# A change to a kernel

A Trainium2 kernel in Tile. Each change is traced through the code before it is run; then its result is given, and at the end why.

## The inputs

From the reference program:

~~~python
D_MODEL = 1024
BATCH = 1
SEQ = 2048
DEPTH = 1
MIX_WIDTH = D_MODEL
FOURIER_WIDTH = MIX_WIDTH // 2
FOURIER_GROUPS = 8
FOURIER_GROUP_DIM = FOURIER_WIDTH // FOURIER_GROUPS
HYENA_WIDTH = MIX_WIDTH - FOURIER_WIDTH
HYENA_ORDER = 2
SHORT_CONV = 3
POS_BANDS = 16
POS_EMB_DIM = 1 + 2 * POS_BANDS
FILTER_HIDDEN = 64
FILTER_INNER_LAYERS = 2
N_DIRECTIONS = 2
IN_WIDTH = FOURIER_WIDTH + (HYENA_ORDER + 1) * HYENA_WIDTH
D_FF = 4 * D_MODEL
DECAY_TARGET = 1e-2
FAST_DECAY_PCT = 0.3
SLOW_DECAY_PCT = 1.5
MAX_DECAY = math.log(DECAY_TARGET) / FAST_DECAY_PCT
MIN_DECAY = math.log(DECAY_TARGET) / SLOW_DECAY_PCT
EPS = 1e-5
kernel_name = 'hybrid_fnet_hyena_parallel_block'
_drawn_inputs = setup_inputs
def setup_inputs(seed: int = 0) -> dict:
    key = jax.random.key(seed)
    ks = jax.random.split(key, 20)
    f32 = jnp.float32
    def nrm(k, shape, scale):
        return jax.random.normal(k, shape, f32) * scale
    def gain(k, shape):
        return 1.0 + 0.02 * jax.random.normal(k, shape, f32)
    return {
        'x': jax.random.normal(ks[0], (BATCH, SEQ, D_MODEL), f32),
        'g_mix': gain(ks[1], (DEPTH, D_MODEL)),
        'w_in': nrm(ks[2], (DEPTH, D_MODEL, IN_WIDTH), D_MODEL ** -0.5),
        'conv_w': nrm(ks[3], (DEPTH, SHORT_CONV, (HYENA_ORDER + 1) * HYENA_WIDTH), SHORT_CONV ** -0.5),
        'conv_b': nrm(ks[4], (DEPTH, (HYENA_ORDER + 1) * HYENA_WIDTH), 0.01),
        'filt_w0': nrm(ks[5], (DEPTH, POS_EMB_DIM, FILTER_HIDDEN), POS_EMB_DIM ** -0.5),
        'filt_b0': nrm(ks[6], (DEPTH, FILTER_HIDDEN), 0.1),
        'filt_w_inner': nrm(ks[7], (DEPTH, FILTER_INNER_LAYERS, FILTER_HIDDEN, FILTER_HIDDEN), FILTER_HIDDEN ** -0.5),
        'filt_b_inner': nrm(ks[8], (DEPTH, FILTER_INNER_LAYERS, FILTER_HIDDEN), 0.1),
        'filt_freq': gain(ks[9], (DEPTH, FILTER_HIDDEN)),
        'filt_w_out': nrm(ks[10], (DEPTH, FILTER_HIDDEN, HYENA_ORDER * N_DIRECTIONS * HYENA_WIDTH), FILTER_HIDDEN ** -0.5),
        'long_d': nrm(ks[11], (DEPTH, HYENA_ORDER, HYENA_WIDTH), 0.1),
        'g_fourier': gain(ks[12], (DEPTH, FOURIER_WIDTH)),
        'g_hyena': gain(ks[13], (DEPTH, HYENA_WIDTH)),
        'w_out': nrm(ks[14], (DEPTH, MIX_WIDTH, D_MODEL), MIX_WIDTH ** -0.5),
        'g_mlp': gain(ks[15], (DEPTH, D_MODEL)),
        'w_fc1': nrm(ks[16], (DEPTH, D_MODEL, D_FF), D_MODEL ** -0.5),
        'w_fc2': nrm(ks[17], (DEPTH, D_FF, D_MODEL), D_FF ** -0.5),
        'g_final': gain(ks[18], (D_MODEL,)),
    }
def setup_inputs(seed=0):
    import zlib
    import numpy as np
    out = dict(_drawn_inputs(seed))
    spreads = {}
    factors = {'g_fourier': 5.386, 'g_hyena': 5.459, 'g_mlp': 3.789, 'g_final': 2.909}
    for name, (base, spread) in spreads.items():
        noise = np.random.default_rng([zlib.crc32(name.encode()), seed]).standard_normal(out[name].shape)
        drawn = base * np.exp(spread * noise) if base else spread * noise
        out[name] = __import__('jax').numpy.asarray(drawn.astype(out[name].dtype))
    for name, factor in factors.items():
        out[name] = (out[name] * factor).astype(out[name].dtype)
    return out
~~~

## The kernel

This version passes the check below. Parts that the changes do not touch are left out, as marked.

~~~python
import math
from contextlib import ExitStack
import numpy as np
import concourse.bass as bass
import concourse.tile as tile
from concourse import mybir
from concourse._compat import with_exitstack
F32 = mybir.dt.float32
FR = mybir.dt.float32r
BF16 = mybir.dt.bfloat16
AF = mybir.ActivationFunctionType
ALU = mybir.AluOpType
EPS = 1e-5
MAX_DECAY = math.log(1e-2) / 0.3
MIN_DECAY = math.log(1e-2) / 1.5
TAU = 2.0 * math.pi
MAGIC = 1.5 * 2.0**23
TAU_PARTS = (6.28125, 0.0019350051879882812, 3.019916e-07)
PI_IN = 3.1415925
def _tables():
    f32, f64 = np.float32, np.float64
    tau = 2.0 * np.pi
    T = {}
# ... lines 24 to 50 left out
    for sp in range(2):
# ... lines 52 to 85 left out
    FF = np.zeros((64, 2, 17, 2, 2, 64), f64)
# ... lines 87 to 91 left out
    R = np.zeros((2, 64, 128), f64)
# ... lines 93 to 102 left out
def _fourier_order():
    order = []
    for b in range(2):
        gs = range(4 * b, 4 * b + 4)
        order += [64 * g + k for g in gs for k in range(1, 32)]
        order += [64 * g + k for c in (gs[:2], gs[2:]) for k in (0, 32) for g in c]
        order += [64 * g + 64 - k for g in gs for k in range(1, 32)]
    return order
P = 128
NT = 16
ORDER = ("m1", "m2", "m6", "m5", "m7", "m3", "m4")
@with_exitstack
def hybrid_block(ctx: ExitStack, tc: tile.TileContext, A, out):
    nc = tc.nc
    DRAM, PSUM = bass.MemoryType.DRAM, bass.MemoryType.PSUM
    dram = ctx.enter_context(tc.tile_pool(name="dram", bufs=1, space=DRAM))
    def scratch(name, shape):
        return dram.tile(shape, F32, tag=name, name=name)
# ... lines 121 to 131 left out
    cpool = ctx.enter_context(tc.tile_pool(name="cpool", bufs=1))
    ps = ctx.enter_context(tc.tile_pool(name="ps", bufs=2, space=PSUM))
    small = ctx.enter_context(tc.tile_pool(name="small", bufs=8))
    def pool(name, side="left"):
        return tc.tile_pool(name=name, bufs=1, side=side, reuse_waits="tile")
    def pa(nm):
        return ps.tile([P, 512], F32, tag="a", name=nm, bufs=8)
    def load(pl, tag, shape, src, bufs=1):
        t = pl.tile(shape, F32, tag=tag, name=tag, bufs=bufs)
        nc.sync.dma_start(t, src)
        return t
    ident = load(cpool, "ident", [P, P], A["ident"])
    gmix = load(cpool, "gmix", [P, 8], A["g_mix"])
    ones = cpool.tile([P, P], F32, tag="ones", name="ones")
    nc.vector.memset(ones, 1.0)
    def split(hi, lo, src, scale=None, eng=None):
        if scale is None:
            nc.scalar.copy(hi, src)
            (eng or nc.vector).tensor_sub(lo, src, hi)
        else:
            nc.scalar.mul(hi, src, scale)
            nc.vector.scalar_tensor_tensor(out=lo, in0=src, scalar=scale, in1=hi, op0=ALU.mult, op1=ALU.subtract)
    def mm3(o, lh, ll, rh, rl, start, stop, more=False):
        nc.tensor.matmul(o, lhsT=lh, rhs=rh, start=start, stop=False, skip_group_check=more)
        nc.tensor.matmul(o, lhsT=lh, rhs=rl, start=False, stop=False, skip_group_check=more)
        nc.tensor.matmul(o, lhsT=ll, rhs=rh, start=False, stop=stop, skip_group_check=more)
    def rsqrt(v, pl, nm, keep=None):
        s, r = (pl.tile(list(v.shape), F32, tag=f"{a}_{nm}", name=f"{a}_{nm}") for a in ("sq", "rc"))
        q = pl.tile(list(v.shape), F32, tag=f"nw_{nm}{keep or ''}", name=f"nw_{nm}", bufs=keep)
# ... lines 161 to 172 left out
    def rms(src, width, junk, nm, keep=None):
        ssq = small.tile([P, 1], F32, tag="ssq", name=f"ssq_{nm}")
        nc.scalar.activation(junk, src, AF.Square, accum_out=ssq)
        v = small.tile([P, 1], F32, tag="var", name=f"v_{nm}")
        nc.vector.tensor_scalar(out=v, in0=ssq, scalar1=1.0 / width, scalar2=EPS, op0=ALU.mult, op1=ALU.add)
        return rsqrt(v, small, "s", keep)
    def transposed(src, nm):
        for b in (0, 4):
            pt = pa(f"pt_{nm}")
            for k in range(4):
                nc.tensor.transpose(pt[:, 128 * k : 128 * k + 128], src[:, 128 * (b + k) : 128 * (b + k) + 128], ident)
            yield b, pt.rearrange("p (k t) -> p k t", k=4)
    x_t = A["x"].rearrange("(p t) d -> p t d", t=NT)
    def fourier_weights(wp):
# ... lines 187 to 189 left out
        for k in range(9):
            if k < 8:
# ... lines 192 to 195 left out
                wt[k] = wp.tile([P, 4, 128], F32, tag="wt", name="wt", bufs=2)
                nc.scalar.copy(wt[k], p.rearrange("p (c d) -> p c d", c=4))
            if k:
# ... lines 199 to 201 left out
                wr = wp.tile([P, 512], F32, tag="wr", name="wr", bufs=2)
# ... lines 203 to 205 left out
    def filter_hidden(fh):
# ... lines 207 to 210 left out
        for half in range(2):
            cur = {}
            for layer in range(3):
                for q in (2 * half, 2 * half + 1):
# ... lines 215 to 218 left out
                    a = fh.tile([P, 512], F32, tag="arg", name="arg", bufs=2)
                    nc.vector.tensor_scalar(out=a, in0=p, scalar1=fb[:, layer : layer + 1], scalar2=fb[:, 3:4], op0=ALU.add, op1=ALU.mult)
                    n = fh.tile([P, 512], F32, tag="turn", name="turn")
# ... lines 222 to 226 left out
                    if layer < 2:
                        cur[q] = fh.tile([P, 512], F32, tag="hid", name="hid", bufs=2)
# ... lines 229 to 231 left out
                    emb = fh.tile([P, 8, P], F32, tag="emb", name="emb", bufs=2)
# ... lines 233 to 239 left out
    def weights_in(wp, sets, stage):
        w = {}
        for h, s in enumerate(sets):
            src = wfd if s < 0 else A["w_in"][:, (1536, 512, 1024)[s] : (1536, 512, 1024)[s] + 512]
            for k in range(8):
                hi, lo = (wp.tile([P, 512], FR, tag=f"{n}{h}{k}", name=f"{n}{h}{k}") for n in ("wh", "wl"))
                pl, tag, bufs = stage[(8 * h + k) % len(stage)]
                if tag != "xt":
                    t = pl.tile([P, 512], F32, tag=tag, name="st", bufs=bufs)
                    nc.sync.dma_start(t, src[128 * k : 128 * k + 128, :])
                elif k % 2 == 0:
                    two = pl.tile([P, 2, 512], F32, tag=tag, name="st2", bufs=bufs)
# ... lines 252 to 261 left out
    def project(ip, fx, cps, sets, uf):
# ... lines 263 to 265 left out
        def fetch(i):
            if uf is None and i < NT:
                t = order[i]
                xts[t] = fx.tile([P, 1024], F32, tag="xt", name="xt", bufs=2)
                for c in (slice(0, 512), slice(512, 1024)) if i == 0 else (slice(0, 1024),):
                    nc.sync.dma_start(xts[t][:, c], x_t[:, t, c])
        def norm(t, xt):
            junk = xt if t == 15 else ip.tile([P, 1024], BF16, tag="junk", name="junk")
            rx[t] = rms(xt, 1024, junk, "x", NT)
        def front(t):
            xh = ip.tile([P, 8, P], FR, tag="xh", name="xh", bufs=2)
            xl = ip.tile([P, 8, P], FR, tag="xl", name="xl", bufs=2)
            xc = ip.tile([P, 8, P], F32, tag="xc", name="xc", bufs=2)
# ... lines 279 to 290 left out
        def convolve(t, h, s, p, r):
            cp, cw = cps[h], cws[s]
            def term(j, tag, bufs):
                m = cp.tile([P, 512], F32, tag=f"{tag}_{h}", name=tag, bufs=bufs)
                nc.vector.scalar_tensor_tensor(out=m, in0=p, scalar=r, in1=cw[:, j, :], op0=ALU.mult, op1=ALU.mult)
                return m
            def neighbour(j, d):
                full = cp.tile([P, 512], F32, tag=f"m2_{h}", name="full")
                nc.scalar.mul(full, p, r)
                m = cp.tile([P, 512], F32, tag=f"nb{j}_{h}", name="nb")
# ... lines 301 to 309 left out
            def finish(acc, m, tt):
                nc.vector.tensor_add(acc, acc, m)
                nc.sync.dma_start(gd[s][:, tt, :], acc)
# ... lines 313 to 335 left out
        after = [[i + 1] if h == 0 and i < 15 else [] for i, h in parts]
        if uf is not None:
            after[1:3] = [], [2]
        for at, (i, h) in enumerate(parts):
# ... lines 340 to 366 left out
            if at % 2:
                yield
    def turned(dst, c, src):
        nc.vector.transpose(dst.rearrange("p c f e -> p c e f")[:, 8 * c : 8 * c + 8], src)
    def fourier(fp, uf, e1f, ffs):
        groups = [(0,)] + [(f, f + 1) for f in range(1, 17, 2)]
        G = fp.tile([P, 128, 32, 2], F32, tag="Gf", name="Gf")
# ... lines 374 to 379 left out
        def rows(i):
            n, p = len(groups[i]), pa("pf2")
            neg = fp.tile([P, 2, P], F32, tag="neg", name="neg", bufs=2)[:, 0:n]
# ... lines 383 to 398 left out
            sb = fp.tile([P, 2, 2, 62], F32, tag="sb", name="sb", bufs=2)[:, 0:n]
            nc.scalar.copy(sb, v[:, :, 132:256].rearrange("p s (c j) -> p s c j", c=2))
            row = fp.tile([P, 2, 388], F32, tag="row", name="row", bufs=2)[:, 0:n]
            def part(c, w):
                return row[:, :, c : c + 2 * w].rearrange("p s (c j) -> p s c j", c=2)
# ... lines 404 to 412 left out
    def filters(ctx, tp, fx, fp, gp, zp, zzs, norms, emb, wo, e1k, f2, dk8, tabs):
        e1h, e1l = (fp.tile([P, P], FR, tag=n, name=n) for n in ("e1h", "e1l"))
        split(e1h, e1l, e1k)
        longd = fp.tile([P, 8], F32, tag="longd", name="longd")
# ... lines 417 to 419 left out
        class Unit:
            def __init__(self, ct, n):
                self.ct, self.n = ct, n
            def generate(self, q):
                if q == 0:
                    i = units.index(self)
                    if i in (1, 4):
                        k = zp.tile([P, 2, 8, 32, 16], FR, tag="zz", name="k")
                        self.k = [k[:, j] for j in range(2)]
                    else:
                        self.k = [(sp if i in (2, 5, 7) else fp).tile([P, 8, 32, 16], FR, tag=n, name=n) for n in ("kh", "kl")]
                    self.acc = fp.tile([P, 4, 128], F32, tag="acc", name="acc", bufs=2)
                if q % 2 == 0:
                    k = 4 * units.index(self) + q // 2
                    for j in (range(8, 12) if k == 8 else (k + 3,) if k > 8 else (k,)):
                        decay(j)
                    self.dec = decs.pop(k)
                dec = self.dec[:, 4 * (q % 2) : 4 * (q % 2) + 4, :]
                p = pa("pk")
                for i in range(4):
                    nc.tensor.matmul(
                        p[:, 128 * i : 128 * i + 128], lhsT=emb[:, 4 * q + i, :], rhs=wo[:, self.n, 128 * self.ct : 128 * self.ct + 128], start=True, stop=True
                    )
                k4 = fp.tile([P, 4, 128], F32, tag="kt", name="kt", bufs=2)
                nc.vector.tensor_mul(k4, p.rearrange("p (l c) -> p l c", l=4), dec)
                if q == 0:
                    self.k0 = fp.tile([1, 128], F32, tag="k0", name="k0", bufs=2)
                    nc.vector.tensor_copy(self.k0, k4[0:1, 0, :])
                hi, lo = (t.rearrange("p c l j -> p l c j")[:, 4 * q : 4 * q + 4] for t in self.k)
                split(hi, lo, k4.rearrange("p l (c j) -> p l c j", c=8), None, nc.gpsimd if q % 2 and self is not units[7] else nc.vector)
                if q == 0:
                    nc.scalar.square(self.acc, k4)
                else:
                    sq = fp.tile([P, 4, 128], F32, tag="sqr", name="sqr", bufs=2)
# ... lines 454 to 458 left out
            def normalise(self):
                i = units.index(self)
                p = pa("psum_k")
                nc.tensor.matmul(p[:, 0:1], lhsT=self.acc[:, 0, :], rhs=ones[:, 0:1], start=True, stop=True)
                v = fp.tile([P, 1], F32, tag="vk", name="vk", bufs=2)
                nc.vector.tensor_scalar(out=v, in0=p[:, 0:1], scalar1=EPS, scalar2=None, op0=ALU.add)
                self.sc = rsqrt(v, fp, "k", 8)
                self.dk = fp.tile([P, 1], F32, tag="dk", name="dk", bufs=2)
                nc.vector.tensor_scalar(out=self.dk, in0=v, scalar1=self.sc, scalar2=longd[:, i : i + 1], op0=ALU.mult, op1=ALU.mult)
                if self.n:
                    both = fp.tile([P, 1], F32, tag="both", name="both", bufs=2)
                    nc.vector.tensor_scalar(out=both, in0=self.sc, scalar1=units[i - 4].sc, scalar2=None, op0=ALU.mult)
                    self.diag = fp.tile([P, 128], F32, tag="diag", name="diag")
                    nc.scalar.mul(self.diag, ident, both)
            def skip(self):
                p = pa("pdk")[0:1, 0:128]
                nc.tensor.matmul(p, lhsT=self.dk, rhs=ident, start=True, stop=False)
                nc.tensor.matmul(p, lhsT=ones[0:1, 0:1], rhs=self.k0, start=False, stop=True)
                hi, lo = (t[0:1, :, 0, :] for t in self.k)
                k0 = p.rearrange("p (c j) -> p c j", c=8)
                nc.scalar.copy(hi, k0)
                nc.vector.tensor_sub(lo, k0, hi)
                if self.n:
                    p = pa("pdiag")
                    nc.tensor.matmul(p[:, 0:128], lhsT=ones, rhs=self.diag, start=True, stop=True)
                    nc.scalar.copy(norms[:, self.ct], p[:, 0:128])
            def scale(self, q, eng):
                z = zzs[0][:, 4 * q : 4 * q + 4, 128 * self.ct : 128 * self.ct + 128]
                eng.tensor_mul(z, z, norms[:, self.ct : self.ct + 1, :].broadcast_to([P, 4, 128]))
            def stage1(self, c):
                if c == 0 and self is units[7]:
                    self.G = fp.tile([P, 64, 32, 2], F32, tag="kh", name="Gk")
                elif c == 0:
                    self.G = gp.tile([P, 64, 32, 2], F32, tag="Gk", name="Gk")
                p = pa("pk1")
                mm3(p, e1h, e1l, self.k[0][:, c], self.k[1][:, c], True, True)
                turned(self.G, c, p.rearrange("p (l c e) -> p c e l", c=8, e=2))
            def stage2(self, q):
                p = pa("pk2")
                for j in range(4):
                    nc.tensor.matmul(p[:, 128 * j : 128 * j + 128], lhsT=f2[:, 4 * q + j, :], rhs=self.G[:, :, 4 * q + j], start=True, stop=True)
                if q % 2 == 0:
                    self.ks = sp.tile([P, 8, 128], F32, tag="ks", name="ks", bufs=3)
                nc.scalar.copy(self.ks[:, 4 * (q % 2) : 4 * (q % 2) + 4, :], p.rearrange("p (f c) -> p f c", f=4))
                if q % 2:
                    dst = kd[self.ct][self.n].rearrange("h p s x -> (p s) h x")[:, :, 512 * q - 512 : 512 * q + 512]
                    nc.sync.dma_start(dst, self.ks.rearrange("p (h f) c -> p h (f c)", h=1).broadcast_to([P, 2, 1024]))
        units = [Unit(ct, n) for n in range(2) for ct in range(4)]
        decs = {}
        def decay(k):
            if k < 32:
                u, q = units[k // 4], 8 * (k % 4)
                pl, tag = (fx, "xt") if k >= 8 and k % 2 else (fp, "dec")
                decs[k] = pl.tile([P, 8, 128], F32, tag=tag, name="dec", bufs=2)
                nc.sync.dma_start(decs[k], A["decay"][u.ct][:, q : q + 8, :])
        for u in units[:2]:
            for q in range(8):
# ... lines 516 to 520 left out
                yield
        sp = ctx.enter_context(pool("spectra", "right"))
        GENERATE = [(3, 5, 7, 7, 9, 11, 13, 15)] * 5 + [(7, 8, 9, 10, 11, 12, 13, 15)]
        LOAD = {(5, 0): 0, (5, 8): 1, (6, 0): 2, (6, 8): 3}
        SCALE = {(6, 5): 0, (6, 6): 1, (6, 8): 2, (6, 9): 3, (6, 10): 4, (6, 11): 5, (7, 10): 6, (7, 12): 7}
        LAST = ((), (), (), (), (), (0, 1, 2), (3, 4, 5), (6, 7))
        for i, u in enumerate(units):
            new = units[i + 1] if i < 7 else None
            def others(step):
# ... lines 530 to 533 left out
                if (i, step) == (6, 5):
                    tabs.append(tp.tile([P, 32, P], F32, tag="emb", name="f2h"))
                    for f in range(0, 32, 8):
                        nc.sync.dma_start(tabs[0][:, f : f + 8], A["f2"][:, f : f + 8])
                if (i, step) in LOAD:
                    cs = slice(128 * LOAD[i, step], 128 * LOAD[i, step] + 128)
                    if not zzs:
                        zzs.append(zp.tile([P, NT, 512], F32, tag="zz", name="zz"))
# ... lines 542 to 561 left out
    def hyena(hp, wp, rp, zz, e1, b1, f2, a2, work):
        def big(nm):
            return (rp if nm == "W" else wp).tile([P, 64, 32, 2], F32, tag=nm, name=nm, bufs=1 if nm == "W" else 2)
        class Block:
            def __init__(self, n, ct):
                self.n, self.ct = n, ct
                self.cs = slice(128 * ct, 128 * ct + 128)
                self.y, self.ahead = {}, {}
            def load(self):
                self.xg = hp.tile([P, NT, 128], F32, tag="xg", name="xg", bufs=2)
                nc.sync.dma_start(self.xg, gd[1 + self.n][:, :, self.cs])
            def spectrum(self, q):
                if self is blocks[7] and q > 3:
                    if q == 4:
                        self.room = rp.tile([P, 4, 2, 4, 128], F32, tag="W", name="ks4")
                    ks = self.room[:, q - 4]
                else:
                    ks = hp.tile([P, 2, 4, 128], F32, tag="ks", name="ks", bufs=4)
                src = kd[self.ct][self.n].rearrange("h p s x -> (h p) s x")[:, :, 512 * q : 512 * q + 512]
                nc.sync.dma_start(ks.rearrange("p s f c -> p s (f c)"), src)
                if q == 0:
                    nc.scalar.copy(ks[64:65, 0, 0, :], ks[64:65, 1, 0, :])
                    for h in (0, 64):
                        nc.gpsimd.memset(ks[h : h + 1, 1, 0, :], 0.0)
                return ks
            def first(self, c):
                if c == 0:
                    self.G = big("G")
                p = pa("pz1")
                lo = 128 * self.ct + 16 * c
                for sp in range(2):
                    nc.tensor.matmul(p[:, 256 * sp : 256 * sp + 256], lhsT=e1[:, sp, :], rhs=zz[:, :, lo : lo + 16], start=True, stop=True)
                turned(self.G, c, p.rearrange("p (l c e) -> p c e l", c=8, e=2))
            def second(self, q):
                ks = self.ahead.pop(q) if q in self.ahead else self.spectrum(q)
                p = pa("pz2")
                for j in range(4):
                    nc.tensor.matmul(p[:, 128 * j : 128 * j + 128], lhsT=f2[:, 4 * q + j, :], rhs=self.G[:, :, 4 * q + j], start=True, stop=True)
                p3 = p.rearrange("p (f c) -> p f c", f=4)
                zs = hp.tile([P, 4, 128], F32, tag="zs", name="zs", bufs=4)
                nc.scalar.mul(zs[0:64], p3[64:128], -1.0)
                nc.scalar.copy(zs[64:128], p3[0:64])
                y = hp.tile([P, 4, 128], F32, tag="y", name="y", bufs=5)
                nc.vector.tensor_mul(y, p3, ks[:, 0])
                nc.gpsimd.tensor_mul(zs, zs, ks[:, 1])
                (nc.gpsimd if q in ((0, 1) if self is blocks[7] else (0, 1, 2, 3)) else nc.vector).tensor_add(y, y, zs)
                self.y[q] = y
            def inverse(self, q):
                if q == 0:
                    self.V = big("V")
                p = pa("pv")
                for j in range(4):
                    nc.tensor.matmul(p[:, 128 * j : 128 * j + 128], lhsT=a2[:, 4 * q + j, :], rhs=self.y[q][:, j, :], start=True, stop=True)
                nc.scalar.copy(self.V[:, :, 4 * q : 4 * q + 4].rearrange("p c f e -> p f c e"), p.rearrange("p (f c e) -> p f c e", f=4, e=2))
            def turn(self, c):
                if c == 0:
                    self.W = big("G" if self is blocks[6] else "W")
                turned(self.W, c, self.V.rearrange("p c f e -> p c e f")[:, 8 * c : 8 * c + 8])
            def gate(self, q):
                p = pa("pb")
                for sp in range(2):
                    h = slice(64 * sp, 64 * sp + 64)
                    rows = self.W[:, :, 16 * sp + 4 * q : 16 * sp + 4 * q + 4].rearrange("p c l e -> p l c e")
                    nc.tensor.matmul(p[h], lhsT=b1[:, h], rhs=rows, start=True, stop=True)
                nc.vector.tensor_mul(
                    zz[:, 4 * q : 4 * q + 4, self.cs], p.rearrange("p (t c) -> p t c", t=4), self.xg[:, 4 * q : 4 * q + 4, :]
                )
        LAG = 3
        TURNS = ((0,), (1,), (2, 3), (4, 5), (6, 7))
        LAST = ((0,), (1, 2), (3, 4), (5, 6), (7,))
        FIRSTS = ((0, 1), (2, 3), (4,), (5,), (6,), (7,), (), ())
        blocks = [Block(n, ct) for n in range(2) for ct in range(4)]
        for k in range(4):
            blocks[0].ahead[k] = blocks[0].spectrum(k)
            nc.sync.dma_start(a2[:, 8 * k : 8 * k + 8], A["a2"][:, 8 * k : 8 * k + 8])
        for c in range(8):
            blocks[0].first(c)
        for i in range(8):
            cur, old, older, new = (blocks[j] if 0 <= j < 8 else None for j in (i, i - 1, i - 2, i + 1))
            for q in range(8):
                if new and q == 7:
                    new.ahead[0] = new.spectrum(0)
                cur.second(q)
                if older and q == 1:
                    for k in range(4):
                        older.gate(k)
# ... lines 648 to 669 left out
                if new:
                    for c in FIRSTS[q]:
                        new.first(c)
        old, older = blocks[7], blocks[6]
        for q in range(8 - LAG, 8):
            old.inverse(q)
# ... lines 676 to 692 left out
    class Out:
        def __init__(self, wp, zp, zz, gy):
            self.wp, self.zp, self.zz, self.gy, self.w, self.begun = wp, zp, zz, gy, [], {}
            self.raw, self.r = {}, {}
        def load(self, hp, k):
            self.raw[k] = hp.tile([P, 2, 4, 128], F32, tag="ks", name="ost", bufs=4).rearrange("p s f c -> p (s f c)")
            nc.sync.dma_start(self.raw[k], A["w_out"][128 * k : 128 * k + 128, :])
        def weights(self, hp, k):
            if k not in self.raw:
                self.load(hp, k)
            if k % 2 == 0:
                n = "GVGV"[k // 2]
                self.pair = self.wp.tile([P, 32, 128], F32, tag=n, name=n, bufs=2).bitcast(FR).rearrange("p (n f) c -> p n (f c)", n=4)
            hi, lo = (self.pair[:, 2 * (k % 2) + j, :] for j in range(2))
            split(hi, lo, self.raw[k], self.gy[:, k : k + 1])
            self.w.append((hi, lo))
        def fourier_rows(self, t, pl, tag, bufs, late=None):
            yf = pl.tile([P, 4, P], F32, tag=tag, name="yf", bufs=bufs)
            if late is not None:
                nc.scalar.copy(yf[:, 0, 0:1], late)
            src = yfd.rearrange("(b q) f c -> q f b c", b=2)
            dst = yf.rearrange("p (b n) c -> p b (n c)", b=2)
            nc.sync.dma_start(dst[0:64], src[:, t, :, 0:256])
            nc.sync.dma_start(dst[64:128], src[:, 16 - t, :, 132:388] if t else src[:, 16, :, 0:256])
            return yf.rearrange("p n c -> p (n c)")
        def parts(self, yn, yh, yl, t=0):
            pt = pa("pt_y")
            for k in range(4):
                nc.tensor.transpose(pt[:, 128 * k : 128 * k + 128], yn[:, 128 * k : 128 * k + 128], turn if t else ident)
            split(yh, yl, pt.rearrange("p (k t) -> p k t", k=4))
            return yh, yl
        def norms(self, hp):
            for t in tokens[0:2]:
                junk = hp.tile([P, 512], BF16, tag="yjunk", name="yjunk")
                self.r[t] = rms(self.zz[:, t, :], 512, junk, "h")
        def multiply(self, p, parts, g, h):
            cols = slice(512 * h, 512 * h + 512)
            for k in range(4):
                w = self.w[4 * g + k]
                mm3(p, parts[0][:, k, :], parts[1][:, k, :], w[0][:, cols], w[1][:, cols], g == 0 and k == 0, g == 1 and k == 3)
        def ahead(self, hp, late):
# ... lines 734 to 737 left out
            for y in rows:
                junk = hp.tile([P, 512], BF16, tag="yjunk", name="yjunk")
                nc.scalar.mul(y, y, rms(y, 512, junk, "f"))
            yield
            for t, yn in zip(tokens, rows):
                fronts.append(self.parts(yn, *(hp.tile([P, 4, P], F32, tag="y", name=n, bufs=5).bitcast(FR) for n in ("yh", "yl")), t))
            yield
            for t, f in zip(tokens, fronts):
                self.begun[t] = [pa("po") for _ in range(2)]
                for h in range(2):
                    self.multiply(self.begun[t][h], f, 0, h)
                yield
    tokens = [8 * blk + j + 4 * h for blk in range(2) for j in range(4) for h in range(2)]
    def project_out(op, work, rp, b):
        quarter = [P, 4, P]
        for tag, shape, dt, bufs in (
# ... lines 754 to 760 left out
            ("es1", quarter, F32, 1),
            *((f"ea{h}{n}", quarter, FR, 1) for n in ("m1", "m2") for h in "hl"),
            ("oyn", [P, 512], F32, 2),
            ("oyf", quarter, F32, 2),
# ... lines 765 to 767 left out
        ):
            op.tile(shape, dt, tag=tag, name=tag, bufs=bufs)
        def front(t):
            r = []
            for g in range(2):
                if g == 0 and t in work.begun:
                    r.append(None)
                    continue
                y = work.zz[:, t, :] if g else work.fourier_rows(t, op, "oyf", 2)
                yn = op.tile([P, 512], F32, tag="oyn", name="oyn", bufs=2)
                yh, yl = (op.tile([P, 4, P], FR, tag=n, name=n, bufs=4) for n in ("oyh", "oyl"))
                nc.scalar.mul(yn, y, work.r[t] if g and t in work.r else rms(y, 512, yn, "fh"[g]))
                r.append(work.parts(yn, yh, yl, 0 if g else t))
            return r
        def back(t, f, z):
            xt = op.tile([P, 1024], F32, tag="oxt", name="oxt", bufs=2)
            nc.sync.dma_start(xt, x_t[:, t, :])
            x2 = op.tile([P, 1024], F32, tag="ox2", name="ox2", bufs=2)
            for h in range(2):
                if f:
                    p = pa("po")
                    work.multiply(p, f, 0, h)
                else:
# ... lines 791 to 796 left out
        def rows_up(x2, wait=()):
            hm = op.tile([P, 1024], F32, tag="hm", name="hm")
            r = rms(x2, 1024, hm, "m")
            nc.vector.scalar_tensor_tensor(out=hm, in0=x2, scalar=r, in1=gml, op0=ALU.mult, op1=ALU.mult)
            for t in wait:
                nc.scalar.copy(t[:, 0:4:2, 0:1], hm[:, 0:2].rearrange("p (k f) -> p k f", k=2))
            dst = op.tile([P, 8, P], F32, tag="raw", name="raw", bufs=3)
            for b, pt in transposed(hm, "m"):
                nc.scalar.copy(dst[:, b : b + 4], pt)
            return dst
        def combine(blk, j, left, right):
            b11, b21, b12, b22 = left[:, 0:4], left[:, 4:8], right[:, 0:4], right[:, 4:8]
            t1, t2, t3, t4 = (op.tile([P, 4, P], F32, tag="tb", name=n, bufs=4) for n in ("t1", "t2", "t3", "t4"))
            eng = nc.vector if 4 * blk + j == 7 else nc.gpsimd
            eng.tensor_sub(t1, b12, b11)
            eng.tensor_sub(t2, b22, t1)
            eng.tensor_sub(t3, b22, b12)
            eng.tensor_sub(t4, b21, t2)
            for n, src in {"m1": b11, "m2": b21, "m3": b22, "m4": t4, "m5": t1, "m6": t2, "m7": t3}.items():
                nc.sync.dma_start(bd[blk][n][:, :, 128 * j : 128 * j + 128], src)
        fronts, old, left = [front(t) for t in tokens[0:3]], None, None
        early = {}
        for i in range(NT + 1):
            if i == 11:
                wa, wb = fc1_weights(rp, 0, 0, old[:, 0:1])
                a11, a12 = wa[:, 0:4], wa[:, 4:8]
                sums = [op.tile([P, 4, P], F32, tag=f"es{j}", name=f"es{j}") for j in range(2)] + [a11, a12]
                for n, src in (("m1", a11), ("m2", a12), ("m5", sums[0]), ("m6", sums[1])):
                    if n == "m5":
                        fc1_sums(nc.gpsimd, wa, wb, sums)
                    early[n] = [op.tile([P, 4, P], FR, tag=f"ea{h}{n}", name=f"ea{h}{n}") for h in "hl"]
                    split(*early[n], src, None, nc.gpsimd)
            if i == 15:
                zf = work.zp.tile([P, NT, 512], FR, tag="zz", name="zf")
                for n, j in (("m1", 0), ("m2", 8)):
                    b[n] = zf[:, j : j + 4], zf[:, j + 4 : j + 8]
                    fc1_tokens(b, 0, n)
            if i < NT:
                x2 = back(tokens[i], *fronts.pop(0))
            else:
                begun = [pa("p1u"), pa("p1m")]
                for p, n in zip(begun, ("m1", "m2")):
                    fc1_product(p, early[n], b[n], True)
                following = fc1_weights(rp, 1, 1)
                ahead = {}
                for n, tag, src in (("m1", "oyn", following[0][:, 0:4]), ("m2", "oyf", following[0][:, 4:8])):
                    ahead[n] = [op.tile([P, 4, P], FR, tag=tag, name=f"eb{h}{n}", bufs=2) for h in "hl"]
                    split(*ahead[n], src)
                for n, tag in (("m5", "G"), ("m6", "V"), ("m3", "G"), ("m7", "V")):
                    t = work.wp.tile([P, 32, 128], F32, tag=tag, name=f"b{n}", bufs=2).bitcast(FR).rearrange("p (n f) c -> p n (f c)", n=8)
# ... lines 847 to 851 left out
            if i == 1:
                gml = load(op, "gml", [P, 1024], A["g_mlp"].broadcast_to([P, 1024]))
            if old is not None:
                up = rows_up(old, [b[n][0] for n in ("m5", "m6", "m7")] if i == NT else ())
                if i % 2:
                    left = up
                else:
                    with tc.high_priority(offset=450 if i == NT else 0):
                        combine(*divmod((i - 1) // 2, 4), left, up)
            old = x2
        with tc.high_priority(offset=500):
            for n in ("m5", "m6"):
                fc1_split(b, n)
        begun += [pa(f"p1{n}") for n in "vum"]
        for p, n in zip(begun[3:], ("m1", "m2")):
            fc1_product(p, ahead[n], b[n], True)
        fc1_product(begun[2], early["m5"], b["m5"], True)
        m1, c = (t.rearrange("p k f -> p (k f)") for t in sums[0:2])
        nc.scalar.copy(m1, begun[0])
        fc1_activate(c, begun[1], m1, nc.scalar, 0, "m1")
        fc1_product(begun[0], early["m6"], b["m6"], False)
        return (wa, wb), following, begun
    w1v = A["w_fc1"].rearrange("(k p) f -> p k f", p=P)
    def fc1_weights(rp, f, pair, late=None):
        r = []
        for j, i in enumerate((f, f + 16)):
            t = rp[:, 2 * pair + j, :].rearrange("p (k f) -> p k f", k=8)
            if late is not None:
                nc.scalar.copy(t[:, 0, 0:1], late)
            nc.sync.dma_start(t, w1v[:, :, 128 * i : 128 * i + 128])
            r.append(t)
        return r
    def fc1_load(b, blk, n):
        nc.sync.dma_start(b[n][1].bitcast(F32), bd[blk][n])
    def fc1_split(b, n, eng=None):
        hi, lo = b[n]
        for k in (slice(0, 2), slice(2, 4)):
            split(hi[:, k], lo[:, k], lo[:, k].bitcast(F32), None, eng)
    def fc1_tokens(b, blk, n):
        fc1_load(b, blk, n)
        fc1_split(b, n)
    def fc1_product(p, a, b, start):
        for k in range(4):
            mm3(p, a[0][:, k, :], a[1][:, k, :], b[0][:, k, :], b[1][:, k, :], start and k == 0, k == 3, not start)
    def fc1_sums(eng, wa, wb, s):
        a11, a12, a21, a22 = wa[:, 0:4], wa[:, 4:8], wb[:, 0:4], wb[:, 4:8]
        eng.tensor_add(s[0], a21, a22)
        eng.tensor_sub(s[1], s[0], a11)
        eng.tensor_sub(s[2], a11, a21)
        eng.tensor_sub(s[3], a12, s[1])
    def fc1_activate(c, p, other, queue, f, n):
# ... lines 903 to 906 left out
        if f < 31:
            if other is not None:
                nc.scalar.activation(c, c, AF.Relu)
            nc.scalar.square(c, c)
# ... lines 911 to 914 left out
    def fc1_store(c, queue, f, n):
        blk, f = divmod(f, 16)
        queue.dma_start(ad[blk][n][f], c)
    w2v = A["w_fc2"].rearrange("(f p) d -> p f d", p=P)
    left, right = slice(0, 512), slice(512, 1024)
    def fc2_rows(blk, n, g):
        f, f2 = slice(2 * g, 2 * g + 2), slice(2 * g + 16, 2 * g + 18)
        b = {
            "m1": w2v[:, f, left],
            "m2": w2v[:, f2, left],
            "m3": w2v[:, f2, right],
            "m4": td[:, f, 2],
            "m5": td[:, f, 0],
            "m6": td[:, f, 3],
            "m7": td[:, f, 1],
        }
        return ad[blk][n][f].rearrange("f p t -> p f t"), b[n]
    def fc2_product(p, j, a, b, start):
        tk = slice(128 * j, 128 * j + 128)
        for g in range(2):
            mm3(p, a[0][:, g, tk], a[1][:, g, tk], b[0][:, g, :], b[1][:, g, :], start and g == 0, g == 1, not start)
    def fc1(mp, rp, zp, b, first, following, begun):
        def weights(wa, wb, step):
            a = {}
            a11, a12, a22 = wa[:, 0:4], wa[:, 4:8], wb[:, 4:8]
            def put(n, src, eng=None):
                a[n] = [mp.tile([P, 4, P], FR, tag=f"a{h}", name=f"a{h}{n}", bufs=9) for h in "hl"]
                split(*a[n], src, None, eng)
            if step == 0:
                s = None, None, a11, a12
            else:
                if step > 1:
                    put("m1", a11)
                    put("m2", a12, nc.gpsimd)
                s = [mp.tile([P, 4, P], F32, tag="sa", name=f"s{j}", bufs=4) for j in range(4)]
                fc1_sums(nc.gpsimd, wa, wb, s)
                put("m6", s[1])
                put("m5", s[0], nc.gpsimd)
            put("m7", s[2])
            put("m3", s[3], nc.gpsimd)
            put("m4", a22, nc.gpsimd)
            return a
        def keep(p, nm):
            t = mp.tile([P, 512], F32, tag="keep", name=nm, bufs=4)
            nc.scalar.copy(t, p)
            return t
        def activate(f, half, h, p, other):
            c = mp.tile([P, 512], F32, tag="c", name="c", bufs=11)
            n = {(0, 0): "m1", (1, 0): "m2", (1, 1): "m4"}.get((half, h))
            fc1_activate(c, p, other, nc.sync if f < 30 else nc.scalar, f, n)
            acts[f, half, h] = c
        def sums(f):
            a11, a12, a21, a22 = (acts.pop((f, *k)) for k in ((0, 0), (1, 0), (0, 1), (1, 1)))
            s1, s2, s4 = (mp.tile([P, 512], F32, tag="c", name=n, bufs=11) for n in ("s1", "s2", "s4"))
            nc.vector.tensor_add(s1, a21, a22)
            nc.vector.tensor_sub(s2, s1, a11)
            nc.vector.tensor_sub(a21, a11, a21)
            nc.vector.tensor_sub(s4, a12, s2)
            for n, t in (("m6", s2), ("m5", s1), ("m3", s4), ("m7", a21)):
                fc1_store(t, nc.sync if f < 30 else nc.scalar, f, n)
        acts = {}
        mp.tile([P, 512], F32, tag="c", name="c", bufs=11)
        mp.tile([P, 512], F32, tag="keep", name="keep", bufs=4)
        for h in "hl":
            mp.tile([P, 4, P], FR, tag=f"a{h}", name=f"a{h}", bufs=9)
        mp.tile([P, 4, P], F32, tag="sa", name="sa", bufs=4)
        b["m4"] = [mp.tile([P, 4, 512], FR, tag=f"b{h}m4", name=f"b{h}m4") for h in "hl"]
        with tc.high_priority(offset=700):
            fc1_load(b, 0, "m4")
            old, nxt = None, weights(*first, 0)
        with tc.high_priority(offset=200):
            for n in ("m7", "m4", "m3"):
                fc1_split(b, n)
        acts[0, 0, 0] = mp.tile([P, 512], F32, tag="c", name="c0", bufs=11)
        nc.sync.dma_start(acts[0, 0, 0], ad[0]["m1"][0])
        for i in range(33):
            def use(p, a, n, start, step):
                if n in a:
                    fc1_product(p, a[n], b[n], start)
                if step == 15:
                    fc1_tokens(b, 1, n)
            if i < 32:
                a = nxt
                if i < 31:
                    nxt = weights(*(fc1_weights(rp, (i + 1) % 16, 1 - i % 2) if i else following), i + 1)
                pu, pm = (pa("p1u"), pa("p1m")) if i > 1 else begun[3 * i : 3 * i + 2]
                use(pu, a, "m1", True, i)
                if i:
                    m1 = keep(pu, "km1")
            if old:
                use(old["u"], old["a"], "m4", False, i - 1)
                activate(i - 1, 1, 0, old["u"], None)
            if i < 32:
                use(pm, a, "m2", True, i)
                if i:
                    activate(i, 0, 0, pm, m1)
            if old:
                use(old["v"], old["a"], "m3", False, i - 1)
                activate(i - 1, 0, 1, old["v"], old["u2"])
                sums(i - 1)
            if i < 32:
                use(pu, a, "m6", False, i)
                with tc.high_priority(offset=400 if i in (0, 15, 16, 17) else 0):
                    u2 = keep(pu, "ku2")
                pv = pa("p1v") if i else begun[2]
                use(pv, a, "m5", True, i)
                use(pu, a, "m7", False, i)
                u3 = keep(pu, "ku3")
                activate(i, 1, 1, pv, u3)
                old = {"u": pu, "v": pv, "a": a, "u2": u2}
        zf = zp.tile([P, 8, 2, 512], FR, tag="zz", name="zf")
        fc2_begun = {}
        for i, n in enumerate(("m1", "m2")):
            parts = []
            for j, v in enumerate(fc2_rows(0, n, 0)):
                t = rp[:, 2 * i + j, :].rearrange("p (f c) -> p f c", f=2)
                nc.sync.dma_start(t, v)
                parts.append((zf[:, 4 * i + 2 * j], zf[:, 4 * i + 2 * j + 1]))
                split(*parts[j], t)
            fc2_begun[n] = [pa("p2" + "um"[i]) for _ in range(4)]
            for j, p in enumerate(fc2_begun[n]):
                fc2_product(p, j, *parts, True)
        return fc2_begun
    def fc2(mp, blk, gfin, begun):
        out_t = out.rearrange("(p t) d -> p t d", t=NT)
        todo = {
            "m1": ("u", True, (0, 0)),
            "m2": ("m", True, (0, 0)),
            "m6": ("u", False, (0, 1)),
            "m5": ("v", True, (1, 1)),
            "m3": ("v", False, (0, 1)),
            "m7": ("u", False, (1, 1)),
# ... lines 1047 to 1049 left out
        if begun:
            steps = [(0, n, e) for e in range(2) for n in ("m1", "m2")] + steps[4:]
        held, raws, parts, acc = {}, {}, {}, {}
        def fetch(k):
            if k < len(steps) and not (begun and k < 2):
                g, n, e = steps[k]
                raws[k] = [load(mp, tag, [P, 2, 512], v, bufs) for (tag, bufs), v in zip((("ra", 10), ("rb", 11)), fc2_rows(blk, n, 2 * g + e))]
        def prepare(k):
            if k in raws:
                parts[k] = []
                for side, t in zip("ab", raws.pop(k)):
                    hl = [mp.tile([P, 2, 512], FR, tag="q", name=f"q{side}{h}{steps[k][1]}", bufs=16) for h in "hl"]
                    split(*hl, t)
                    parts[k].append(hl)
        def residual(t0):
            for t in range(t0, t0 + 4):
                acc[t] = load(mp, "acc", [P, 1024], x2d[:, 8 * blk + t, :], 12)
        junk = mp.tile([P, 1024], BF16, tag="mjunk", name="mjunk")
        def finish(i):
            t = acc[i]
            r = rms(t, 1024, junk, "o")
            nc.vector.scalar_tensor_tensor(out=t, in0=t, scalar=r, in1=gfin, op0=ALU.mult, op1=ALU.mult)
            nc.sync.dma_start(out_t[:, 8 * blk + i, :], t)
        ssq = {}
        def squares(i, c):
            s = small.tile([P, 1], F32, tag="ssq", name="ssq_l")
            nc.scalar.activation(junk[:, c], acc[i][:, c], AF.Square, accum_out=s)
            nc.gpsimd.tensor_mul(acc[i][:, c], acc[i][:, c], gfin[:, c])
            return s
        def finish_last(i):
            s, v = squares(i, left), small.tile([P, 1], F32, tag="var", name="v_l")
            nc.vector.tensor_add(s, s, ssq[i])
            nc.vector.tensor_scalar(out=v, in0=s, scalar1=1.0 / 1024, scalar2=EPS, op0=ALU.mult, op1=ALU.add)
            r = rsqrt(v, small, "s")
            for c, queue in ((right, nc.scalar), (left, nc.sync)):
                t = acc[i][:, c]
                if queue is nc.scalar:
                    nc.scalar.mul(t, t, r)
                else:
                    nc.vector.tensor_scalar(out=t, in0=t, scalar1=r, scalar2=None, op0=ALU.mult)
                queue.dma_start(out_t[:, 8 * blk + i, c], t)
        def use(k, j):
            g, n, e = steps[k]
            bank, start, (rows, cols) = todo[n]
            if k in parts:
                if start and e == 0:
                    held[bank, j] = pa(f"p2{bank}")
                fc2_product(held[bank, j], j, *parts[k], start and e == 0)
            else:
                held[bank, j] = begun[n][j]
            if e == 0:
                return
            i = j + 4 * rows
            t = acc[i][:, 512 * cols : 512 * cols + 512]
            nc.vector.tensor_add(t, t, held[bank, j])
            if g == 3 and blk == 1 and i in (6, 7):
                if n == "m7":
                    ssq[i] = squares(i, right)
                elif n == "m4":
                    finish_last(i)
            elif g == 3 and n in ("m3", "m4"):
                finish(i)
        AHEAD = 8
        with tc.high_priority(offset=300):
            for k in range(5 if begun else 4):
                fetch(k)
# ... lines 1116 to 1136 left out
    def run(*steps):
        live = list(steps)
        while live:
            live = [g for g in live if next(g, live) is not live]
    fxs = ctx.enter_context(ExitStack())
    fx = fxs.enter_context(pool("fx"))
    with pool("ip") as ip, pool("cp1") as cp1:
        with pool("cp0", "right") as cp0:
            run(project(ip, fx, (cp0, cp1), (1, 2), None), filter_hidden(cp0), fourier_weights(cp0))
        zstack, tabs, early = (ctx.enter_context(ExitStack()) for _ in range(3))
        zp = zstack.enter_context(pool("zp", "right"))
        uf = zp.tile([P, NT, 512], F32, tag="zz", name="uf")
# ... lines 1149 to 1152 left out
        def second_weights(room, tiles):
            rows = A["w_fc2"].rearrange("(h f p) d -> p h f d", h=2, p=P)
            room = room.rearrange("p f c -> p (f c)").rearrange("p (n h d) -> p n h d", n=2, h=2)
            for f, tile_f in enumerate(tiles):
                t = room[:, f % 2]
                nc.scalar.copy(t[:, 0, 0:1], uf[:, tile_f, 0:1])
                nc.sync.dma_start(t, rows[:, :, f, :])
                b11, b12, b21, b22 = (t[:, h, 512 * e : 512 * e + 512] for h in range(2) for e in range(2))
# ... lines 1161 to 1166 left out
        def tables():
# ... lines 1168 to 1171 left out
            got.append(cpool.tile([8, 128], F32, tag="dk8", name="dk8"))
            for n in range(2):
                nc.sync.dma_start(got[-1][4 * n : 4 * n + 4, :], A["long_d"].rearrange("a (c n) j -> n (a c) j", n=2)[n])
            f2, emb = (pl.tile([P, 32, P], F32, tag=n, name=n) for pl, n in ((tp, "f2"), (tp, "emb")))
# ... lines 1176 to 1185 left out
            for f in (1, 5, 9, 11, 13, 15):
# ... lines 1187 to 1191 left out
                t = fx.tile([P, n, 2, P], F32, tag="xt" if n > 2 else "st", name="ff", bufs=6 - n)
# ... lines 1193 to 1200 left out
    norms = early.enter_context(pool("norms", "right")).tile([P, 4, 128], F32, tag="norms", name="norms")
# ... lines 1202 to 1214 left out
    zz, = zzs
    b1 = load(tabs.enter_context(pool("tabs2", "right")), "b1", [P, P], A["b1"])
    with pool("raws") as rp:
        with pool("wts") as wp:
# ... lines 1219 to 1222 left out
            raws = rp.tile([P, 32, 128], F32, tag="W", name="W").rearrange("p (n f) c -> p n (f c)", n=4)
# ... lines 1224 to 1229 left out
    with pool("fc2") as mp:
        mp.tile([P, 2, 512], F32, tag="ra", name="ra", bufs=10)
        mp.tile([P, 2, 512], F32, tag="rb", name="rb", bufs=11)
        mp.tile([P, 2, 512], FR, tag="q", name="q", bufs=16)
        mp.tile([P, 1024], BF16, tag="mjunk", name="mjunk")
        mp.tile([P, 1024], F32, tag="gfin", name="gfin")
        mp.tile([P, 1024], F32, tag="acc", name="acc", bufs=12)
# ... lines 1237 to 1239 left out
def kernel(**inputs):
# ... lines 1241 to 1268 left out
    for name, a in arrays.items():
        a = np.ascontiguousarray(a)
        feed[f"in_{name}"] = a
        A[name] = nc.dram_tensor(f"in_{name}", a.shape, mybir.dt.from_np(a.dtype), kind="ExternalInput").ap()
    out = nc.dram_tensor("out_0", (2048, 1024), F32, kind="ExternalOutput").ap()
# ... lines 1274 to 1278 left out
~~~

## The check

Each version is built for the chip and then run in the instruction-level simulator with its race detector on. The run must end, and the outputs must be finite and agree with the reference within bounds. A version can fail by a data race, a semaphore race, a deadlock, NaN or inf, wrong values, a read of memory that it has not written, or a refusal by the build. The simulator fills memory that was never written with NaN and refuses most reads of bytes that still belong to an earlier tile. Tile gives a tile its slot at its first write; tiles of one tag take their slots in the order in which the code first writes them, while other ready work may be reordered; a deadlock over slots is found when the kernel is built.

## Change 1, to the kernel above

~~~diff
--- before.py
+++ after.py
@@ -584,14 +584,19 @@
                     for h in (0, 64):
                         nc.gpsimd.memset(ks[h : h + 1, 1, 0, :], 0.0)
                 return ks
-            def first(self, c):
-                if c == 0:
-                    self.G = big("G")
-                p = pa("pz1")
-                lo = 128 * self.ct + 16 * c
-                for sp in range(2):
-                    nc.tensor.matmul(p[:, 256 * sp : 256 * sp + 256], lhsT=e1[:, sp, :], rhs=zz[:, :, lo : lo + 16], start=True, stop=True)
-                turned(self.G, c, p.rearrange("p (l c e) -> p c e l", c=8, e=2))
+            def first(self, s):
+                if s == 0:
+                    self.G, self.z1 = big("G"), {}
+                for sp, c in ((0, s), (1, s - 1)):
+                    if 0 <= c < 8:
+                        if sp == 0:
+                            self.z1[c] = pa("pz1")
+                        h, lo = slice(64 * sp, 64 * sp + 64), 128 * self.ct + 16 * c
+                        nc.tensor.matmul(
+                            self.z1[c][:, 256 * sp : 256 * sp + 256], lhsT=e1[h, sp, :], rhs=zz[h, :, lo : lo + 16], start=True, stop=True
+                        )
+                if s:
+                    turned(self.G, s - 1, self.z1.pop(s - 1).rearrange("p (l c e) -> p c e l", c=8, e=2))
             def second(self, q):
                 ks = self.ahead.pop(q) if q in self.ahead else self.spectrum(q)
                 p = pa("pz2")
@@ -629,13 +634,13 @@
         LAG = 3
         TURNS = ((0,), (1,), (2, 3), (4, 5), (6, 7))
         LAST = ((0,), (1, 2), (3, 4), (5, 6), (7,))
-        FIRSTS = ((0, 1), (2, 3), (4,), (5,), (6,), (7,), (), ())
+        FIRSTS = ((0, 1), (2, 3), (4,), (5,), (6,), (7,), (8,), ())
         blocks = [Block(n, ct) for n in range(2) for ct in range(4)]
         for k in range(4):
             blocks[0].ahead[k] = blocks[0].spectrum(k)
             nc.sync.dma_start(a2[:, 8 * k : 8 * k + 8], A["a2"][:, 8 * k : 8 * k + 8])
-        for c in range(8):
-            blocks[0].first(c)
+        for s in range(9):
+            blocks[0].first(s)
         for i in range(8):
             cur, old, older, new = (blocks[j] if 0 <= j < 8 else None for j in (i, i - 1, i - 2, i + 1))
             for q in range(8):
@@ -954,9 +959,10 @@
             put("m3", s[3], nc.gpsimd)
             put("m4", a22, nc.gpsimd)
             return a
-        def keep(p, nm):
+        def keep(p, nm, i):
             t = mp.tile([P, 512], F32, tag="keep", name=nm, bufs=4)
-            nc.scalar.copy(t, p)
+            with tc.high_priority(offset=400 if i in (0, 15, 16, 17) else 0):
+                nc.scalar.copy(t, p)
             return t
         def activate(f, half, h, p, other):
             c = mp.tile([P, 512], F32, tag="c", name="c", bufs=11)
@@ -1000,7 +1006,7 @@
                 pu, pm = (pa("p1u"), pa("p1m")) if i > 1 else begun[3 * i : 3 * i + 2]
                 use(pu, a, "m1", True, i)
                 if i:
-                    m1 = keep(pu, "km1")
+                    m1 = keep(pu, "km1", i)
             if old:
                 use(old["u"], old["a"], "m4", False, i - 1)
                 activate(i - 1, 1, 0, old["u"], None)
@@ -1014,12 +1020,11 @@
                 sums(i - 1)
             if i < 32:
                 use(pu, a, "m6", False, i)
-                with tc.high_priority(offset=400 if i in (0, 15, 16, 17) else 0):
-                    u2 = keep(pu, "ku2")
+                u2 = keep(pu, "ku2", i)
                 pv = pa("p1v") if i else begun[2]
                 use(pv, a, "m5", True, i)
                 use(pu, a, "m7", False, i)
-                u3 = keep(pu, "ku3")
+                u3 = keep(pu, "ku3", i)
                 activate(i, 1, 1, pv, u3)
                 old = {"u": pu, "v": pv, "a": a, "u2": u2}
         zf = zp.tile([P, 8, 2, 512], FR, tag="zz", name="zf")
~~~

### Trace

1. The diff, in order.
 - `first(self, s)`: one step now issues two 64-partition matmuls, the `sp=0` half of group `s` and the `sp=1` half of group `s-1`. It touches `e1`, `zz`, PSUM tag "a" (8 slots), a new dict `self.z1`, and `self.G`.
 - `FIRSTS`: step 8 is added at q=6.
 - Start-up loop: nine steps in place of eight.
 - `keep(p, nm, i)`: the copy gets a priority offset of 400 for i in 0, 15, 16, 17. It touches tag "keep" (4 slots).
 - Calls for `km1`, `ku2` and `ku3`: `i` is passed, and the outer priority block around `ku2` goes.

2. Run `first`.
 - s=0: `big("G")`, `z1={}`, `z1[0]=pa(...)`, and columns 0:256 from rows 0:64. The pair (1,-1) is skipped, and so is `turned`.
 - s=1: `z1[1]` columns 0:256 are written, then `z1[0]` columns 256:512 from rows 64:128, then `turned(G, 0, z1.pop(0))`.
 - s=4: `z1[4]` low, `z1[3]` high, turn 3.
 - s=8: c=8 is skipped, `z1[7]` high is written, turn 7.
 - All eight groups get both halves before their transpose. Each bank is 512 fp32, so it is fully written and no NaN column reaches `G`.

3. Does dropping half of the contraction change values? The old product summed all 128 partitions with `e1[:, sp, :]`; the new one takes only `64*sp : 64*sp+64`. It is equal only if the other rows of `e1` are zero. The table lines are left out, so the printed uses have to show it.
 - `gate` writes `p[h]` for h = 64·sp.. from `W` columns `16*sp + 4*q ..`, and stores partition for partition into `zz`. Partition 64·sp+a therefore holds residues l = 16·sp+t.
 - `first` turns its output with `(l c e)`, l being 32 wide. Column half `sp` carries t = 0..15, which is l = 16·sp+t.
 - The second-order blocks 4 to 7 read the `zz` that `gate` wrote, so both layouts are one. A transform over a at fixed l can draw only on partitions 64·sp+a.
 - `fourier_rows` agrees: partitions 64:128 take mirrored row `16 - t`, or row 16 at t=0, which is token 32a+16+t.
 The convolution cannot be right in the passing version with nonzero rows in the other half, because residue l would mix with l±16. What is dropped is multiplication by zero.

4. Are the operands legal? `e1[h, sp, :]` is [64,128] and `zz[h, :, lo:lo+16]` is [64,16,16]. Both start at partition 0 or 64, as the Trainium skill's TensorE page requires of row tiles. The output starts at partition 0, 256 columns, inside one bank. The group size is unchanged, and `lo + 16` reaches 128·3+112+16 = 512 for ct=3, c=7, the edge of `zz`.

5. `start=True` on the high half clears the written-bits of the whole bank. The low half is already final and nothing adds to it later. The PSUM page says only bits are cleared and data stays, so columns 0:256 survive.

6. Two row tiles now write one bank. The PSUM page warns that TensorE writes from different row tiles into one bank and quadrant collide if simultaneous, and queue order alone does not separate them. The TensorE order at start-up is (0,c0)→A; (0,c1)→B, (1,c0)→A; (0,c2)→C, (1,c1)→B; and so on.
 - Between (0,c0) and (1,c0), both on A, stands (0,c1), on the same row tile as (0,c0). It cannot stream until (0,c0) has streamed, and matmuls start and end in program order.
 - Last trip: (0,c7)→H, (1,c6)→G, (1,c7)→H. The last waits for row tile 1 behind (1,c6), which started after (0,c7) and has the same 256 columns. By then (0,c7) has streamed.
 - Pairs that can overlap, such as (0,c1) with (1,c0) or (1,c0) with (0,c2), use different live tiles and so different banks.

7. Can the scheduler remove the separator? If (0,c+1) lacks a free slot while (1,c) is ready, (1,c) might be placed right behind (0,c). At start-up there are eight groups for eight slots. In the main loop a step at q≥2 is separated from the next by `second(q)`, four full-array matmuls. Steps 0,1 and 2,3 are pairs within one q, where the separator is only other halves, the next low half among them. Here a full ring of banks could let the order slip. The printed code does not show such a moment, but no printed line forbids it either; this stays a residual risk.

8. Slots of tag "a": one `z1` tile is held from one step to the next. The longest gap is q=0 to q=1: `second` takes one, `older.gate` four, then the new `pz1`; any inverse sits in left-out lines and would likely add one. Even in strict rotation that is about seven later tiles, under the eight needed to come back to the held slot. No cycle shows in the printed lines.

9. Readers of `G` and `zz`. Step 8 at q=6 finishes `G` of the new block before its `second(0)` in the next i. Block 4 reads columns 0:128 of `zz` during i=3, while `older.gate` for block 0 ran at i=2, q=1. Later rewrites of `zz` come from gates that follow the reads, and Tile tracks those dependencies. The first write of `G` moves from step 0 to step 1, both at q=0, so tag order with block 6's `big("G")` in i=7 is unchanged.

10. `keep`: all three call sites pass `i`, and it has no other printed call. Priority does not remove the dependencies: `ku2` still reads `pu` after m6 and before m7, and `ku3` after m7. Tag "keep" is still first written as km1, ku2, ku3. Raising all three together puts km1 and ku3 level with the ku2 that was raised already. For i=0 km1 is not made, as before. A copy becomes ready only after its matmuls, so no new slot cycle follows.

11. Weighing: values hold by the layout argument, every bank column is written before its read, and slots and tags hold. The riskiest access is the `sp=1` write into the bank that the `sp=0` row tile wrote. It is closed, apart from reordering, by the stagger `for sp, c in ((0, s), (1, s - 1))`. The forecast is a pass, with a PSUM bank conflict as the main alternative.

Verdict before the run: it passes the check (chance of passing: 77 in 100).

### Result

The version failed with a data race.

~~~text
PsumBankConflict: PSUM bank conflict (core 0): PE WRITE(pz1_5735) and the earlier PE WRITE(pz1_5735) both use PSUM bank 0, partitions 0-31, and nothing orders them: the earlier instruction is PE instruction #2554 and engine PE is only synchronized with PE instructions through #2529. PSUM collision: two Tensor Engine matmuls from different row tiles (stationary operands at SBUF partitions 0 and 64, tiling mode 64x128) write the same PSUM bank quadrant (partitions 0-127 and 0-127) without ordering. The PE array runs different row tiles of one tiling mode concurrently; on trn2 this is NRT error 1004 (PSUM_COLLISION) at 4 or more fp32 columns per matmul and silently wrong sums at 1-2 columns.
Prior Instruction I-5736 :  PE Matmult wait:S[Activation_49]>=470 out=[dt.float32@pz1_5735_set:[[512, 128], [1, 256]]] in=[dt.float32@zz_5233_set:[[8192, 64], [512, 16], [1, 16]], dt.float32@e1z_2591_set:[[256, 64], [1, 128]]] start_tensor_calc=True stop_tensor_calc=True tile_size=(64, 128) tile_position=(0, 0) 
Current Instruction I-5739 :  PE Matmult out=[dt.float32@pz1_5735_set+256:[[512, 128], [1, 256]]] in=[dt.float32@zz_5233_set+524288:[[8192, 64], [512, 16], [1, 16]], dt.float32@e1z_2591_set+16512:[[256, 64], [1, 128]]] start_tensor_calc=True stop_tensor_calc=True tile_size=(64, 128) tile_position=(64, 0)  update:S[PE_49]+=3
~~~

## Trying a fix

The message names two TensorE writes to one tile, `pz1_5735`: I-5736 fills columns 0:256 from row tile (0, 0), and I-5739 fills columns from 256 on from row tile (64, 0). Both cover partitions 0-127 of bank 0. TensorE is synchronised only through its instruction #2529, while the earlier write is #2554. The change's slices `e1[h, sp, :]` and `zz[h, :, lo : lo + 16]` made these row tiles; `e1[:, sp, :]` used the whole array. Step 6 took the stagger for an order, but Tile adds only queue order here. A repair can put a semaphore-guarded step between the halves. A ScalarE copy from column 0 to column 256 reads the first write and is overwritten by the second. Separate banks would split the 32-wide `l` that `turned` takes. `gate` splits output columns only.

~~~diff
--- before.py
+++ after.py
@@ -596,4 +596,6 @@
                             self.z1[c][:, 256 * sp : 256 * sp + 256], lhsT=e1[h, sp, :], rhs=zz[h, :, lo : lo + 16], start=True, stop=True
                         )
+                        if sp == 0:
+                            nc.scalar.copy(self.z1[c][:, 256:257], self.z1[c][:, 0:1])
                 if s:
                     turned(self.G, s - 1, self.z1.pop(s - 1).rearrange("p (l c e) -> p c e l", c=8, e=2))
~~~

The copy waits for the low matmul, and the high matmul must wait for the copy because it overwrites column 256, so TensorE is synchronised past the earlier write for every group. The high half has `start=True`, so the copied value vanishes. No tile or slot is added. One short ScalarE instruction per group may shift the schedule. The remaining doubt is whether the left-out rows of `e1` are zero, which the first failure could have hidden. Chance of passing: 84 in 100.

The patched version passed the check.

The run confirms the added order and, for the checked inputs, the half contractions; the patched version was not run on a chip. The patch cures the fault: `nc.scalar.copy` reads column 0 after the low half and writes column 256 before the high half. One group's halves share a bank, so their missing order was the fault itself; the high half of group `s - 1` still needs no copy of group `s`, whose low half may run beside it in another bank. One correction: "`gate` splits output columns only" is inexact, since `p[h]` splits output partitions. No other printed place needs mending.

## Why change 1 failed

The deciding rule is in the message and in the Trainium skill's PSUM page: different row tiles may not access one bank at the same time, and software must synchronise them. Disjoint columns do not help. In the passing kernel `first` used all 128 rows per matmul, so its bank had no second row tile.

Harm on a chip was not run. The matmul of the next group, if it stands between, may separate the writes in time. That would be timing, not a synchronisation.

The trace in hindsight. Step 6 named the right pair and warning, then closed it with "It cannot stream until (0,c0) has streamed" and "By then (0,c7) has streamed". The intervening matmul goes to another bank and does not make PE wait for the low half to complete. Program order of starts and ends is not a completion wait, and the very warning it quoted says queue order is insufficient across row tiles. It also left out the drain into PSUM after streaming.

Step 7 looked only for slot pressure that might remove the separator, and it counted the four matmuls of `second(q)` as a separation. The fault needs no slot pressure: with the separator in place, the two halves still have only queue order between them. Step 11 repeated the closure. The printed code had no access by another engine to a group's tile between its low and high writes, since the `turned` that reads that tile comes after both; that showed the missing wait before the run.

Step 3's zero-row argument agrees with the patched version, which keeps the half contractions and passes.

To carry over. When matmuls take their operands from different row tiles, such as partitions 0:64 and 64:128, check whether they write the same quadrant of one PSUM bank. If they do, and in one tiling mode, demand a completion wait or an explicit drain between them, or give each row tile its own bank. An interposed matmul on another bank is not such a wait, even where it may separate them in time.
